# A change to a kernel

A Trainium2 kernel in raw Bass. Each change is traced through the code before it is run; then its result is given, and at the end why.

## The inputs

From the reference program:

~~~python
D_MODEL = 1024
BATCH = 1
SEQ = 256
DEPTH = 2
HEAD_DIM = 64
ROT_DIM = HEAD_DIM // 4
ROPE_THETA = 500000.0
NORM_EPS = 1e-6
Q_BLOCK = 128
D_FF = 2816
NEG_INF = -1e30
A_GROUPS = 4
A_CHUNK = 128
A_WIDTH = A_GROUPS * HEAD_DIM
B_HEADS = 12
B_KV_HEADS = 3
B_WIDTH = B_HEADS * HEAD_DIM
B_KV_WIDTH = B_KV_HEADS * HEAD_DIM
CMP_LEN = 32
CMP_STRIDE = 16
CMP_HIDDEN = 256
SLC_BLOCK = 64
SLC_TOPN = 8
WINDOW = 512
N_BRANCH = 3
FORCE_SCORE = 1e4
C_HEADS = 8
C_WIDTH = C_HEADS * HEAD_DIM
IDX_HEADS = 4
IDX_DIM = 32
IDX_ROT = IDX_DIM // 4
DSA_TOPK = 256
D_HEADS = 8
D_WIDTH = D_HEADS * HEAD_DIM
MOBA_BLOCK = 256
MOBA_TOPK = 3
EVEN_SPLITS = (2 * A_WIDTH, B_WIDTH) + (B_KV_WIDTH,) * 6 + (B_HEADS * N_BRANCH,)
ODD_SPLITS = (C_WIDTH, HEAD_DIM, HEAD_DIM, IDX_HEADS * IDX_DIM, IDX_DIM, IDX_HEADS, D_WIDTH, D_WIDTH, D_WIDTH)
EVEN_IN = sum(EVEN_SPLITS)
ODD_IN = sum(ODD_SPLITS)
MIX_OUT = A_WIDTH + B_WIDTH
N_EVEN = (DEPTH + 1) // 2
N_ODD = DEPTH // 2
DEPTH_2 = 1
def setup_inputs(seed=0):
    out = dict(first_inputs(seed))
    for name, value in second_inputs(seed + 1).items():
        if name != "x":
            out[name + "_2"] = value
    return out
def setup_inputs(seed=0):
    import zlib
    import numpy as np
    out = dict(_drawn_inputs(seed))
    spreads = {}
    factors = {'ev_cmp_pos_k': 4.312,
     'g_mix_2': 3.409,
     'w1_2': 3.445,
     'w2_2': 3.109,
     'a0_2': 3.999,
     'k_k_2': 62.1,
     'k_a_2': 2.902,
     'lnx_g_2': 58.16,
     'lnx_b_2': 40.218,
     'b_rgate_2': 34.49,
     'b_igate_2': 18.587,
     'g_ffn_2': 2.749,
     'b_rg_2': 6.04,
     'b_re_2': 27.786,
     'g_final_2': 28.014,
     'conv_b_2': 7.695,
     'b_ada_f_2': 3.105}
    for name, (base, spread) in spreads.items():
        noise = np.random.default_rng([zlib.crc32(name.encode()), seed]).standard_normal(out[name].shape)
        drawn = base * np.exp(spread * noise) if base else spread * noise
        out[name] = jnp.asarray(drawn.astype(out[name].dtype))
    for name, factor in factors.items():
        out[name] = (out[name] * factor).astype(out[name].dtype)
    return out
~~~

## The kernel

This version passes the check below. Parts that the changes do not touch are left out, as marked.

~~~python
from contextlib import ExitStack
import numpy as np
import concourse.bass as bass
from concourse import mybir
ALU = mybir.AluOpType
ACT = mybir.ActivationFunctionType
F32 = mybir.dt.float32
F32R = mybir.dt.float32r
I32 = mybir.dt.int32
U32 = mybir.dt.uint32
AX = mybir.AxisListType
P = 128
T = 256
D = 1024
NEG = -1e30
RING = 4
SLOT = 2048
SPLIT_TAGS = {a + b for a in ("f1_0", "f2_0", "f1_1", "f2_1", "moe") for b in "gud"} | {"evin", "odin", "win2"}
NAR = 30400
SRING = 5
UNITS = {"ffn": 11, "moe": 32}
def slot_order():
    o = []
    def units(tag, n):
        for u in range(n):
            o.extend([(tag + "g", u), (tag + "u", u), (tag + "d", u)])
    units("f1_0", 11)
    o.extend([("evin", g, a) for g in range(5) for a in range(2)])
    o.extend([("cmpk", 0), ("cmpk", 1), ("cmpv", 0), ("cmpv", 1)])
    o.extend([("evout", g) for g in range(4)])
    units("f2_0", 11)
    units("f1_1", 11)
    o.extend([("odin", g, a) for g in range(5) for a in range(2)])
    o.extend([("odout", g) for g in range(4)])
    units("f2_1", 11)
    o.extend([("ada", g) for g in range(32)])
    o.extend([("win2", g) for g in range(18)])
    o.extend([("pb", g) for g in range(2)] + [("pa", g) for g in range(2)])
    o.extend([("wout2", g) for g in range(4)])
    units("moe", 32)
    return o
COLS = [
# ... lines 43 to 50 left out
CONSTS = [
# ... lines 52 to 54 left out
def offsets(spec):
    at, out = 0, {}
    for n, w in spec:
        out[n] = (at, w)
        at += w
    return out, at
COFF, NCOL = offsets(COLS)
KOFF, NCON = offsets(CONSTS)
def const_array():
    a = np.zeros((P, NCON), np.float32)
    def put(n, v):
        o, w = KOFF[n]
        a[:v.shape[0], o:o + w] = v.reshape(v.shape[0], w)
# ... lines 68 to 93 left out
    def __init__(self, sem=None, val=None):
        self.sem, self.val, self.used = sem, val, False
class Prog:
    ENG = ("pe", "act", "dve", "pool", "sp")
    def __init__(self, nc, ctx):
        self.nc = nc
        self.q = {e: [] for e in self.ENG}
        self.sem = {e: ctx.enter_context(nc.semaphore("s_" + e)) for e in self.ENG}
        self.last = {e: None for e in self.ENG}
    def op(self, e, fn, after=(), chain=None):
        t = Tok(self.sem[e])
        after = [a for a in flat(after) if a is not None]
        if (chain if chain is not None else e in ("act", "dve", "pool")) and self.last[e] is not None:
            after.append(self.last[e])
        for a in after:
            a.used = True
        self.q[e].append((fn, after, t, 1))
        if fn is not None:
            self.last[e] = t
        return t
    def dma(self, e, fn, sem, val, after=()):
        t = Tok(sem, val)
        after = [a for a in flat(after) if a is not None]
        for a in after:
            a.used = True
        self.q[e].append((fn, after, t, 16))
        return t
# ... lines 121 to 143 left out
def flat(x):
    if x is None or isinstance(x, Tok):
        return [x] if x is not None else []
    out = []
    for y in x:
        out += flat(y)
    return out
def build(nc, W, S, K, XI, POS, OUT):
    with ExitStack() as ctx:
        def sb(name, shape, dt=F32):
            return ctx.enter_context(nc.sbuf_tensor(name, shape, dt))
# ... lines 155 to 158 left out
        cols = sb("cols", [P, NCOL])
        cons = sb("cons", [P, NCON])
        XT = sb("XT", [P, 8, T])
        SQ = sb("SQ", [P, 8, T])
        RS = sb("RS", [P, T])
        pos = sb("pos", [P, 2], I32)
        small = sb("small", [P, 512])
        with ExitStack() as c2:
            AR = c2.enter_context(nc.sbuf_tensor("AR", [P, NAR], F32))
        with ExitStack() as c2:
            HH = c2.enter_context(nc.sbuf_tensor("HH", [P, 8, T], F32R))
            HL = c2.enter_context(nc.sbuf_tensor("HL", [P, 8, T], F32R))
            AH = c2.enter_context(nc.sbuf_tensor("AH", [P, 4, T], F32R))
            AL = c2.enter_context(nc.sbuf_tensor("AL", [P, 4, T], F32R))
            AF = c2.enter_context(nc.sbuf_tensor("AF", [P, 4, T], F32))
            WGAP = c2.enter_context(nc.sbuf_tensor("WGAP", [P, NAR - 7168 - SRING * 4096], F32))
            WH = c2.enter_context(nc.sbuf_tensor("WH", [P, SRING, SLOT], F32R))
            WL = c2.enter_context(nc.sbuf_tensor("WL", [P, SRING, SLOT], F32R))
        ps = ctx.enter_context(nc.psum_tensor("ps", [P, 8, 512], F32))
        wsem = [ctx.enter_context(nc.semaphore(f"w{i}")) for i in range(RING)]
        isem = [ctx.enter_context(nc.semaphore(f"i{i}")) for i in range(5)]
        osem = ctx.enter_context(nc.semaphore("o"))
        def C(n, a=None, b=None):
            o, w = COFF[n]
            a, b = (0, w) if a is None else (a, b)
            return cols[:, o + a:o + b]
        def KC(n, a=None, b=None):
            o, w = KOFF[n]
            a, b = (0, w) if a is None else (a, b)
            return cons[:, o + a:o + b]
        ident = KC("ident")
        t_x = g.dma("act", lambda e: e.dma_start(XT[:, :, :], XI), isem[0], 16)
        t_k = g.dma("act", lambda e: e.dma_start(cons[:, :], K), isem[1], 16)
        t_c = g.dma("act", lambda e: e.dma_start(cols[:, :], S), isem[2], 16)
# ... lines 193 to 197 left out
        def load(after=()):
            n = st["load"]
            if n >= len(order):
                return
            st["load"] += 1
            freed[n] = g.dma("sp", lambda e, n=n: e.dma_start(ring[:, n % RING, :], W[n]),
                             wsem[n % RING], 16 * (n // RING + 1), after)
        for _ in range(RING):
            load()
        def take(key):
            n = st["take"]
            assert order[n] == key, (order[n], key)
            st["take"] += 1
            s = Slot()
            s.t, s.n = freed[n], n
            s.ap = ring[:, n % RING, :]
            return s
        read = {}
        def done(s, tok):
            read[s.n] = tok
            while st["load"] < len(order) and st["load"] - RING in read:
                load([read[st["load"] - RING]])
# ... lines 220 to 233 left out
        guard = [None]
        def split_upto():
            while sp_st["n"] < min(len(order_split), sp_st["on"]):
                n = sp_st["n"]
                if rprev[n] is not None and rprev[n] not in sread:
                    return
                i = order_split[n]
                if i != st["take"] or i not in freed:
                    return
                s = take(order[i])
                r = rpos[n]
                prev = sread.get(rprev[n])
                hs = []
                for q in range(4):
                    c = slice(q * 512, q * 512 + 512)
                    a = op("act", lambda e, c=c, r=r, s=s: e.activation(WH[:, r, c], s.ap[:, c], ACT.Copy), [s.t, prev, guard], chain=False)
                    b = op("dve", lambda e, c=c, r=r, s=s: e.tensor_tensor(WL[:, r, c], s.ap[:, c], WH[:, r, c].bitcast(F32), ALU.subtract),
                           [s.t, prev, guard, a], chain=False)
                done(s, b)
                stok[n] = b
                sp_st["n"] += 1
        class Pair:
            def __init__(self, h, l, n=None, t=None):
                self.h, self.l, self.n, self.t = h, l, n, t
            def view(self, f):
                return Pair(f(self.h), f(self.l), self.n, self.t)
        def enable(n_tags):
            sp_st["on"] = max([spos[i] for i in order_split if order[i][0] in n_tags]) + 1
            split_upto()
        def wtake(key):
            n = ssl.setdefault("n", 0)
            ssl["n"] = n + 1
            assert order[order_split[n]] == key, (key, order[order_split[n]])
            split_upto()
            r = rpos[n]
            return Pair(WH[:, r, :], WL[:, r, :], n, stok[n])
        def wdone(p, tok):
            sread[p.n] = tok
            split_upto()
        def mm3(out, A, B, start, stop, after=(), skip=False):
            op("pe", lambda e: e.matmul(out, A.h, B.h, start=start, stop=False, skip_group_check=skip), after)
            op("pe", lambda e: e.matmul(out, A.h, B.l, start=False, stop=False, skip_group_check=skip))
            return op("pe", lambda e: e.matmul(out, A.l, B.h, start=False, stop=stop, skip_group_check=skip))
        def mm(out, lhsT, rhs, start, stop, after=(), skip=False, tr=False):
            if tr:
                return op("pe", lambda e: e.transpose(out, lhsT, rhs), after)
            return op("pe", lambda e: e.matmul(out, lhsT, rhs, start=start, stop=stop, skip_group_check=skip), after)
        def tt(e, out, a, b, o, after=(), chain=None):
            return op(e, lambda q: q.tensor_tensor(out, a, b, o), after, chain)
        def ts(e, out, a, s1, s2, o0, o1=None, after=(), chain=None):
            if o1 is None:
                return op(e, lambda q: q.tensor_scalar(out, a, s1, None, o0), after, chain)
            return op(e, lambda q: q.tensor_scalar(out, a, s1, s2, o0, o1), after, chain)
        def rsq(out, a, after=(), pw=-0.5):
            x = act(out, a, ACT.Sqrt, [after, g.last["dve"]])
            if pw < 0:
                return op("dve", lambda q: q.reciprocal(out, out), [x])
            op("dve", None, [x], chain=False)
            return x
        def stt(out, a, s, b, o0, o1, after=(), chain=None):
            return op("dve", lambda q: q.scalar_tensor_tensor(out=out, in0=a, scalar=s, in1=b, op0=o0, op1=o1), after, chain)
        def act(out, a, f, after=(), chain=None, **kw):
            return op("act", lambda q: q.activation(out, a, f, **kw), after, chain)
        def cp(e, out, a, after=(), chain=None):
            if e == "act":
                return act(out, a, ACT.Copy, after, chain)
            return op(e, lambda q: q.tensor_copy(out, a), after, chain)
        bank = {i: [] for i in range(8)}
        def norm(gain, xtoks, eps, shift=None, gaintok=(), out=SQ, bk=7, outfree=(), split=True):
            tk = []
            for i in range(4):
                tk.append(act(SQ[:, 2 * i:2 * i + 2, :], XT[:, 2 * i:2 * i + 2, :], ACT.Square, [xtoks, t_k]))
            for k in range(8):
                m = mm(ps[:, bk, 0:T], KC("ones"), SQ[:, k, :], k == 0, k == 7, [tk[k // 2], bank[bk] if k == 0 else ()])
            a = ts("dve", RS[:, :], ps[:, bk, 0:T], 1.0 / D, eps, ALU.mult, ALU.add, [m])
            bank[bk] = [a]
            rsq(RS[:, :], RS[:, :], pw=-0.5)
            r = []
            for k in range(0, 8, 2):
                for kk in (k, k + 1):
                    x = stt(out[:, kk, :], XT[:, kk, :], gain[:, kk:kk + 1], RS[:, :], ALU.mult, ALU.mult, [t_c, gaintok, outfree], chain=kk == 0)
                    if shift is not None:
                        x = ts("dve", out[:, kk, :], out[:, kk, :], shift[:, kk:kk + 1], None, ALU.add, after=[gaintok, x], chain=False)
                if split:
                    y = cp("act", HH[:, k:k + 2, :], out[:, k:k + 2, :], [x, guard], chain=False)
                    z = tt("dve", HL[:, k:k + 2, :], out[:, k:k + 2, :], HH[:, k:k + 2, :].bitcast(F32), ALU.subtract, [y, guard], chain=False)
                    r += [(x, z)] * 2
                else:
                    r += [x] * 2
            return r
        HP = [Pair(HH[:, k, :], HL[:, k, :]) for k in range(8)]
        def units(tag, n, ht, scale_unit=None):
            firstw = [list(bank[b]) for b in range(4)]
            nb = 4 if scale_unit is None else 3
            used = {}
            readd = {}
            def down(u, j, wd, tok, last):
                m = None
                for d in range(8):
                    first = u == 0 and j == 0 and d % 2 == 0
                    m = mm3(ps[:, d // 2, (d % 2) * T:(d % 2) * T + T], wd.view(lambda w: w[:, j * 1024 + d * 128:j * 1024 + (d + 1) * 128]),
                            Pair(AH[:, (2 * u + j) % 4, :], AL[:, (2 * u + j) % 4, :]), first, last,
                            [wd.t, tok, firstw[d // 2] if first else ()], skip=True)
                readd[2 * u + j] = m
                if j == 1:
                    wdone(wd, m)
                return m
            pend = None
            wds = {}
            for u in range(n):
                wg, wu = wtake((tag + "g", u)), wtake((tag + "u", u))
                if scale_unit is not None and u == 0:
                    nextcw = scale_unit(0)
                for j in range(2):
                    i = 2 * u + j
                    b = 4 + i % nb
                    for k in range(8):
                        mm3(ps[:, b, 0:T], wg.view(lambda w: w[:, k * 256 + j * 128:k * 256 + j * 128 + 128]), HP[k], k == 0, k == 7,
                            [wg.t, ht[k], bank[b] if k == 0 else ()])
                    for k in range(8):
                        mu = mm3(ps[:, b, T:2 * T], wu.view(lambda w: w[:, k * 256 + j * 128:k * 256 + j * 128 + 128]), HP[k], k == 0, k == 7, [wu.t])
                    if j == 1:
                        wdone(wg, mu)
                        wdone(wu, mu)
                    si = i % 4
                    a = act(AF[:, si, :], ps[:, b, 0:T], ACT.Silu, [mu, used.get(i - 4), guard], chain=False)
                    x = tt("dve", AF[:, si, :], AF[:, si, :], ps[:, b, T:2 * T], ALU.mult, [a, mu], chain=False)
                    bank[b] = [x]
                    if scale_unit is not None:
                        x = tt("dve", AF[:, si, :], AF[:, si, :], nextcw[0], ALU.mult, [x, nextcw[1]], chain=False)
                        bank[7] = [x]
                    y = cp("act", AH[:, si, :], AF[:, si, :], [x, readd.get(i - 4)], chain=False)
                    z = tt("dve", AL[:, si, :], AF[:, si, :], AH[:, si, :].bitcast(F32), ALU.subtract, [y, readd.get(i - 4)], chain=False)
                    used[i] = z
                    if pend is not None:
                        m = down(*pend, False)
                    if scale_unit is not None and j == 1 and u + 1 < n:
                        nextcw = scale_unit(u + 1)
                    if j == 0:
                        wds[u] = wtake((tag + "d", u))
                    pend = (u, j, wds[u], z)
            return down(*pend, True)
        def ffn(tag, gain, xtoks):
            ht = norm(gain, xtoks, 1e-6)
            m = units(tag, 11, ht)
            r = []
            for b in range(4):
                xv = XT[:, 2 * b:2 * b + 2, :].rearrange("p a t -> p (a t)")
                x = stt(xv, ps[:, b, :], 0.5, xv, ALU.mult, ALU.add, [m], chain=False)
                bank[b] = [x]
                r.append(x)
            return r
        def proj_tok(tag, ncol, Z, ht, free=()):
            r = []
            for gi in range(5):
# ... lines 389 to 405 left out
        def proj_out(tag, O, otoks, xin):
            OT = SQ
            tks = {}
            for n in range(4):
                b = n
                for q in range(4):
                    th, k = divmod(4 * n + q, 8)
                    m = mm(ps[:, b, q * 128:(q + 1) * 128], O[:, th, k * 128:(k + 1) * 128], ident, 1, 1,
                           [otoks, bank[b] if q == 0 else ()], tr=True)
                th, k0 = divmod(4 * n, 8)
                x = cp("act" if n % 2 else "dve", OT[:, k0:k0 + 4, th * 128:(th + 1) * 128],
                       ps[:, b, :].rearrange("p (k t) -> p k t", k=4), [m], chain=False)
                bank[b] = [x]
                tks[n] = x
            r = []
            for gi in range(4):
                s = take((tag, gi))
                w = s.ap.rearrange("p (k n) -> p k n", k=8)
                b = 4 + gi
                for j in range(2):
                    for k in range(8):
                        m = mm(ps[:, b, j * T:(j + 1) * T], w[:, k, j * 128:(j + 1) * 128], OT[:, k, :], k == 0, k == 7,
                               [s.t, list(tks.values()), bank[b] if k == 0 and j == 0 else ()])
                done(s, m)
                xv = XT[:, 2 * gi:2 * gi + 2, :].rearrange("p a t -> p (a t)")
                x = tt("dve", xv, ps[:, b, :], xv, ALU.add, [m], chain=False)
                bank[b] = [x]
                r.append(x)
            return r
        posf = small[:, 0:2]
        ang = small[:, 16:32]
        kk_ = small[:, 32:48]
# ... lines 438 to 440 left out
        for th in range(2):
            ts("dve", ang[:, th * 8:(th + 1) * 8], KC("inv"), posf[:, th:th + 1], None, ALU.mult, after=[t_k])
        MAGIC = 12582912.0
# ... lines 444 to 451 left out
        PI = 3.1415925
# ... lines 453 to 475 left out
        def ev():
            evn[0] += 1
            return "act" if evn[0] % 2 else "dve"
        def headT(Z, c0, nh, dst, after, banks, hd=64):
# ... lines 480 to 492 left out
        def attention(items, SB, PT, stats, maskof, finish):
            n = len(items)
            stage = {}
            def s_stage(i):
                br, th, heads, qT, kT, V, deps = items[i]
                nk = 128 * (th + 1)
                b0 = 2 * (i % 2)
                sview = ps[:, b0:b0 + 2, :].rearrange("p b n -> p (b n)")[:, 0:4 * nk]
                for q, h in enumerate(heads):
                    for kb in range(th + 1):
                        m = mm(sview[:, q * nk + kb * 128:q * nk + kb * 128 + 128], qT(h)[:, th, :], kT(h)[:, kb, :], True, True,
                               [deps, bank[b0] if q == 0 else (), bank[b0 + 1] if q == 0 else ()])
                sbv = SB[:, i % 2, 0:4 * nk].rearrange("p (h k) -> p h k", h=4)
                mk, mt = maskof(br, th)
                mk = mk.unsqueeze(1).broadcast_to([P, 4, nk])
                x = stt(sbv, sview.rearrange("p (h k) -> p h k", h=4), 0.125, mk, ALU.mult, ALU.add,
                        [m, mt, stage.get(("pt", i - 2))])
                bank[b0] = bank[b0 + 1] = [x]
                mx = stats[:, i, 0:4]
                op("dve", lambda e: e.tensor_reduce(mx, sbv, AX.X, ALU.max))
                y = ts("dve", mx, mx, -1.0, None, ALU.mult)
                for q in range(4):
                    z = act(sbv[:, q, :], sbv[:, q, :], ACT.Exp, [y], chain=False, bias=stats[:, i, q:q + 1],
                            accum_out=stats[:, i, 4 + q:5 + q])
                w = op("dve", lambda e: e.reciprocal(stats[:, i, 8:12], stats[:, i, 4:8]), [z])
                stage[("e", i)] = z
                stage[("r", i)] = w
            def o_stage(i):
                br, th, heads, qT, kT, V, deps = items[i]
                nk = 128 * (th + 1)
                sbv = SB[:, i % 2, 0:4 * nk].rearrange("p (h k) -> p h k", h=4)
                ob = 6 + i % 2
                blk = [(q, kb) for q in range(4) for kb in range(th + 1)]
                ptk = []
                for c in range(0, len(blk), 4):
                    b = 4 + (c // 4)
                    for w, (q, kb) in enumerate(blk[c:c + 4]):
                        m = mm(ps[:, b, w * 128:(w + 1) * 128], sbv[:, q, kb * 128:(kb + 1) * 128], ident, 1, 1,
                               [stage[("e", i)], bank[b] if w == 0 else ()], tr=True)
                    x = cp("act" if c else "dve", PT[:, i % 2, c * 128:c * 128 + 512], ps[:, b, :], [m, stage.get(("o", i - 2))], chain=False)
                    bank[b] = [x]
                    ptk.append(x)
                stage[("pt", i)] = m
                for q, h in enumerate(heads):
                    for kb in range(th + 1):
                        w = blk.index((q, kb))
                        m = mm(ps[:, ob, q * 64:(q + 1) * 64], PT[:, i % 2, w * 128:(w + 1) * 128], V(h, kb),
                               kb == 0, kb == th, [ptk, bank[ob] if q == 0 and kb == 0 else ()])
                stage[("o", i)] = m
                x = finish(i, items[i], ps[:, ob, 0:256].rearrange("p (h d) -> p h d", h=4), stats[:, i, 8:12], [m, stage[("r", i)]])
                bank[ob] = [x]
                return x
            s_stage(0)
            for i in range(n):
                if i + 1 < n:
                    s_stage(i + 1)
                last = o_stage(i)
            return last
        def carve(*segs):
            segs = [list(x) for x in segs]
            def get(n):
                for sg_ in segs:
                    if sg_[1] - sg_[0] >= n:
                        sg_[0] += n
                        return AR[:, sg_[0] - n:sg_[0]]
                raise AssertionError((n, segs))
            return get
        RB = NAR - SRING * 4096
        enable({"f1_0d", "evin"})
        xt = ffn("f1_0", C("n1_0"), [t_x])
        ht = norm(C("nm_0"), xt, 1e-6)
        get = carve((4096, RB))
        Z = get(2 * 2468).rearrange("p (a n) -> p a n", a=2)
        get = carve((0, 2048), (RB, NAR), (2048, 4096))
        O = get(2 * 1024).rearrange("p (a n) -> p a n", a=2)
        zt = proj_tok("evin", 2468, Z, ht)
        QN = get(3072)[0:64, :].rearrange("p (a h t) -> p a h t", a=2, h=12)
# ... lines 570 to 590 left out
        blk = get(2 * 16 * 45).rearrange("p (w l h n) -> p w l h n", w=2, l=16, h=3)
# ... lines 592 to 618 left out
        KCT = get(48)[0:64, 0:45]
# ... lines 620 to 622 left out
        bank[4] = [tkc]
# ... lines 624 to 628 left out
        VB = get(3 * 256).rearrange("p (g r d) -> p g r d", g=3, r=4)
        op("dve", lambda e: e.memset(VB, 0.0))
        for gi in range(3):
# ... lines 632 to 634 left out
        for gi in range(3):
            for r in range(4):
                tvb = cp("dve", VB[32 * r:32 * r + 32, gi, r, :], ps[32 * r:32 * r + 32, 5, gi * 64:(gi + 1) * 64], [m])
        bank[5] = [tvb]
        tmp = get(2 * 576)
        trq = rope(Z, 512, 18, 64, 8, tmp, [zt_all, tqn])
        QT = get(3072)[0:64, :].rearrange("p (a h t) -> p a h t", a=2, h=12)
        KT = get(2 * 3 * 2 * 128)[0:64, :].rearrange("p (a h t) -> p a h t", a=2, h=6)
        tq = headT(Z, 512, 12, QT, trq, [0, 1])
        tk = headT(Z, 1280, 6, KT, trq, [2, 3])
# ... lines 645 to 701 left out
        SB = SQ[:, :, :].rearrange("p (a b) t -> p a (b t)", a=2)
        PT = get(2048).rearrange("p (a n) -> p a n", a=2)
        stats = small[:, 200:344].rearrange("p (i n) -> p i n", n=12)
        otmp = get(256).rearrange("p (h d) -> p h d", h=4)
        items = []
        for br in range(2):
# ... lines 708 to 714 left out
        def fin_even(i, item, o, r, after):
            br, th, heads = item[0], item[1], item[2]
            tt("dve", r, r, gv[:, th, heads[0]:heads[0] + 4, 1 + br], ALU.mult, after)
            y = tt("dve", otmp, o, r.unsqueeze(2).broadcast_to([P, 4, 64]), ALU.mult)
            z = Ob[:, th, heads[0]:heads[0] + 4, :]
            fin_last[0] = tt("dve", z, z, otmp, ALU.add)
            return y
# ... lines 722 to 725 left out
        xt = proj_out("evout", O, [fin_last[0]], xt)
        enable({"f1_1d", "odin"})
        xt = ffn("f2_0", C("n2_0"), xt)
        xt = ffn("f1_1", C("n1_1"), xt)
        ht = norm(C("nm_1"), xt, 1e-6)
        get = carve((4096, RB))
        Z = get(2 * 2340).rearrange("p (a n) -> p a n", a=2)
        get = carve((0, 2048), (RB, NAR), (2048, 4096))
        O = get(2 * 1024).rearrange("p (a n) -> p a n", a=2)
# ... lines 735 to 739 left out
        IT = get(2 * 5 * 128)[0:32, :].rearrange("p (a h t) -> p a h t", a=2, h=5)
        ti = headT(Z, 2176, 5, IT, r1, [0, 1], hd=32)
        QT = get(2 * 17 * 128)[0:64, :].rearrange("p (a h t) -> p a h t", a=2, h=17)
        tq = headT(Z, 0, 17, QT, r2, [2, 3])
        KT = get(2 * 8 * 128)[0:64, :].rearrange("p (a h t) -> p a h t", a=2, h=8)
        tk = headT(Z, 1088, 8, KT, r2, [4, 5])
        wi = small[:, 104:112].rearrange("p (a h) -> p a h", a=2)
        twi = ts("dve", wi, Z[:, :, 2336:2340], 0.5, None, ALU.mult)
        MS = get(384)
# ... lines 749 to 752 left out
        for th in range(2):
# ... lines 754 to 774 left out
        SB = SQ[:, :, :].rearrange("p (a b) t -> p a (b t)", a=2)
        PT = get(2048).rearrange("p (a n) -> p a n", a=2)
        items = []
        for br in (1, 0):
# ... lines 779 to 788 left out
        def fin_odd(i, item, o, r, after):
            br, th, heads = item[0], item[1], item[2]
            h0 = heads[0] + 8 * br
            fin_last[0] = tt("dve", Oh[:, th, h0:h0 + 4, :], o, r.unsqueeze(2).broadcast_to([P, 4, 64]), ALU.mult, after)
            return fin_last[0]
        attention(items, SB, PT, stats,
                  lambda br, th: (KC("madd%d" % th), t_k) if br else ((MS[:, 0:128] if th == 0 else MS[:, 128:384]), mtok), fin_odd)
        guard[0] = [fin_last[0], g.last["pe"], g.last["act"], g.last["dve"]]
        enable({"f2_1d"})
        xt = proj_out("odout", O, [fin_last[0]], xt)
        xt = ffn("f2_1", C("n2_1"), xt)
        xt = norm(C("nf"), xt, 1e-6, out=XT, split=False)
        MOD = small[:, 344:408]
        cs = small[:, 408:416]
        t0 = act(cs, C("c"), ACT.Silu, [t_c])
        for gi in range(32):
            s = take(("ada", gi))
            w = s.ap.rearrange("p (k n) -> p k n", k=8)
            for j in range(2):
                for k in range(8):
                    m = mm(ps[:, 6, 2 * gi + j:2 * gi + j + 1], w[:, k, j * 128:(j + 1) * 128], cs[:, k:k + 1], k == 0, k == 7,
                           [s.t, t0, bank[6] if gi == 0 and j == 0 and k == 0 else ()])
            done(s, m)
        tmod = tt("dve", MOD, ps[:, 6, 0:64], C("b_ada"), ALU.add, [m])
        bank[6] = [tmod]
        gm = small[:, 416:440]
        for n, (gn, o) in enumerate((("g_mix", 8), ("g_ffn", 32), ("g_final", 56))):
            tgm = stt(gm[:, 8 * n:8 * n + 8], MOD[:, o:o + 8], 1.0, C(gn), ALU.add, ALU.mult)
        ht = norm(gm[:, 0:8], xt, 1e-6, shift=MOD[:, 0:8], gaintok=[tgm, tmod])
        enable({"win2"})
        get = carve((4096, RB + 4096))
        RKV = get(12 * T).rearrange("p (c t) -> p c t", c=12)
        XG = get(8 * T + 12)
        XB = XG[:, 0:4 * (T + 3)].rearrange("p (c t) -> p c t", c=4)
        GB = XG[:, 4 * (T + 3):8 * T + 12].rearrange("p (c t) -> p c t", c=4)
        SG = get(16 * T).rearrange("p (c t) -> p c t", c=16)
        tz = op("pool", lambda e: e.memset(XB[:, :, 0:3], 0.0), [xt])
        pj = []
        for gi in range(18):
# ... lines 828 to 843 left out
                x = act(SG[:, c - 20:c - 18, :], pv, ACT.Sigmoid, [m], chain=False)
            bank[b] = [x]
            pj.append(x)
        get = carve((0, 4096), (RB + 4096 - 692, NAR))
        MG = get(2048).rearrange("p (c t) -> p c t", c=8)
        XX = get(2048).rearrange("p (i t) -> p i t", i=16)
        DX = AR[:, NAR - 2048:NAR].rearrange("p (c t) -> p c t", c=8)
# ... lines 851 to 854 left out
        LW = get(4 * T).rearrange("p (c t) -> p c t", c=4)
        AI = get(4 * T).rearrange("p (c t) -> p c t", c=4)
        GG_ = get(4 * T).rearrange("p (c t) -> p c t", c=4)
# ... lines 858 to 887 left out
        DX = SQ
# ... lines 889 to 905 left out
        XC = get(4 * T).rearrange("p (c t) -> p c t", c=4)
# ... lines 907 to 910 left out
        GR, GI = xm[:, 0:4, :], xm[:, 4:8, :]
# ... lines 912 to 923 left out
        A_, U_ = XB[:, :, 0:T], RKV
        B_ = DX[:, 0:4, :]
# ... lines 926 to 935 left out
        YB = GB
        tyb = tt("dve", YB, XC, GB, ALU.mult)
        def proj_p(tag, Y, ytok, half, acc, b0):
            for gi in range(2):
                s = take((tag, gi))
# ... lines 941 to 961 left out
        for q in range(3):
            X = RKV[:, 4 * q:4 * q + 4, :]
# ... lines 964 to 976 left out
        bank[4] = bank[5] = [x]
# ... lines 978 to 986 left out
        BN = XC
        x = tt("dve", BN, pv, Vr, ALU.mult, [m])
        bank[4] = bank[5] = [x]
        ts("dve", LW, LW, -float(np.exp(-0.5)), None, ALU.mult, after=[outs[0]])
        CU = DX[:, 0:4, :]
# ... lines 992 to 994 left out
        PP = xm[:, 4:8, :]
# ... lines 996 to 1003 left out
        BT = AI
# ... lines 1005 to 1011 left out
        TM = {}
# ... lines 1013 to 1027 left out
        SA = d4.rearrange("p c t -> p (c t)").rearrange("p (j h v) -> p j h v", j=2, h=8)
        UT = Rr.rearrange("p c t -> p (c t)").rearrange("p (q c v) -> p q c v", q=4, c=4)
        GM = get(16 * 512).rearrange("p (i n) -> p i n", i=16)
# ... lines 1031 to 1043 left out
        TN = XG[:, 0:2048].rearrange("p (i t) -> p i t", i=16)
# ... lines 1045 to 1090 left out
        AV = TN[:, 0:8, :].rearrange("p n t -> p (n t)").rearrange("p (i v) -> p i v", i=16)
# ... lines 1092 to 1099 left out
        WT = XX[:, 0:8, :].rearrange("p (c j) t -> p c j t", c=4)
# ... lines 1101 to 1158 left out
        Y = RKV[:, 0:4, :]
# ... lines 1160 to 1162 left out
        Y2 = RKV[:, 4:8, :]
        def headsum(src, after, b0=4):
            for c in range(4):
                m = mm(ps[:, b0 + c // 2, (c % 2) * T:(c % 2) * T + T], KC("bones"), src[:, c, :], True, True, [after, bank[b0 + c // 2] if c % 2 == 0 else ()])
            return m
        m = headsum(Y, [x])
        x = stt(Y, pv, -1.0 / 64, Y, ALU.mult, ALU.add, [m])
        bank[4] = bank[5] = [x]
# ... lines 1171 to 1173 left out
        bank[4] = bank[5] = [x]
# ... lines 1175 to 1184 left out
        for gi in range(4):
# ... lines 1186 to 1198 left out
        xt = r
        ht = norm(gm[:, 8:16], xt, 1e-6, shift=MOD[:, 24:32], gaintok=[tgm], outfree=[m])
        get = carve((7168, RB))
        LG = get(2 * 36).rearrange("p (a n) -> p a n", a=2)
        for th in range(2):
# ... lines 1204 to 1207 left out
        bank[4] = bank[5] = [x]
# ... lines 1209 to 1221 left out
        for gi in range(1, 4):
# ... lines 1223 to 1226 left out
        EW = get(80).rearrange("p (a n) -> p a n", a=2)
        op("dve", lambda e: e.memset(EW, -3e38))
        EL = EW[:, :, 0:32].rearrange("p a (g e) -> p a g e", g=4)
# ... lines 1230 to 1248 left out
        for a in range(2):
            m = mm(ps[0:32, 6, a * 128:(a + 1) * 128], ELf[:, a, :], ident, 1, 1, [x, bank[6] if a == 0 else ()], tr=True)
        CW = get(T)
        tcw = cp("dve", CW[0:32, :], ps[0:32, 6, 0:T], [m])
        bank[6] = [tcw]
        def scale_unit(u):
            o = 0
            m = mm(ps[:, 7, o:o + T], ident[0:32, u:u + 1].broadcast_to([32, 128]), CW[0:32, :], True, True,
                   [tcw, bank[7]])
            return ps[:, 7, o:o + T], m
        m = units("moe", 32, ht, scale_unit)
        r = []
        for c in range(8):
            x = stt(XT[:, c, :], ps[:, c // 2, (c % 2) * T:(c % 2) * T + T], MOD[:, 40 + c:41 + c], XT[:, c, :], ALU.mult, ALU.add, [m], chain=False)
            r.append(x)
            bank[c // 2] = [x]
        ht = norm(gm[:, 16:24], r, 1e-6, shift=MOD[:, 48:56], gaintok=[tgm], outfree=[m], split=False)
        for n in range(4):
            to = g.dma("sp", lambda e, n=n: e.dma_start(OUT[:, 2 * n:2 * n + 2, :], SQ[:, 2 * n:2 * n + 2, :]), osem, 16 * (n + 1), [ht[2 * n + 1]])
        op("sp", lambda e: e.wait_ge(osem, 64) and None, [])
        assert st["take"] == len(order)
        block = ctx.enter_context(nc.Block())
        g.emit(block)
def pack_weights(i):
    def units(tag, wg, wu, wd):
        n = wd.shape[0] // 256 if wd.ndim == 2 else wd.shape[0]
        for u in range(n):
            if wd.ndim == 2:
                gg, uu, dd = wg[:, 256 * u:256 * u + 256], wu[:, 256 * u:256 * u + 256], wd[256 * u:256 * u + 256]
            else:
                gg, uu, dd = wg[u], wu[u], wd[u]
            out[(tag + "g", u)] = kcols(gg)
            out[(tag + "u", u)] = kcols(uu)
            out[(tag + "d", u)] = kcols(dd)
    def kcols(w):
        k = w.shape[0] // 128
        return w.reshape(k, 128, w.shape[1]).transpose(1, 0, 2).reshape(128, -1)
# ... lines 1286 to 1302 left out
        for gi in range(5):
# ... lines 1304 to 1310 left out
        for gi in range(m.shape[1] // 256):
            out[(tag, gi)] = kcols(m[:, 256 * gi:256 * gi + 256])
    for tag, m in (("pa", i["p_a_2"][0]), ("pb", i["p_b_2"][0])):
        for gi in range(2):
# ... lines 1315 to 1317 left out
    W = np.empty((len(order), P, SLOT), np.float32)
# ... lines 1319 to 1323 left out
    def put(n, v):
        o, w = COFF[n]
        a[:v.shape[0], o:o + w] = v.reshape(v.shape[0], w)
    def col(v):
        return v.reshape(-1, P).T
# ... lines 1329 to 1366 left out
def kernel(**inputs):
# ... lines 1368 to 1376 left out
    args = [nc.dram_tensor(n, a.shape, mybir.dt.from_np(a.dtype), kind="ExternalInput").ap() for n, a in arrays.items()]
    out = nc.dram_tensor("out_0", (P, 8, T), F32, kind="ExternalOutput").ap()
# ... lines 1379 to 1383 left out
~~~

## The check

Each version is built for the chip and then run in the instruction-level simulator with its race detector on. The run must end, and the outputs must be finite and agree with the reference within bounds. A version can fail by a data race, a semaphore race, a deadlock, NaN or inf, wrong values, a read of memory that it has not written, or a refusal by the build. The simulator fills memory that was never written with NaN and refuses most reads of bytes that still belong to an earlier tile. The race detector takes semaphore waits and drains, with what follows from them, as order. Queue order serves between TensorE's matmuls and transposes, except in the row-tile case below; on another engine it does not order a compute instruction's write after an earlier compute instruction's read, whatever the distance. It also counts as data races, when nothing orders them, two engines on one PSUM bank and 32-partition quadrant, reads included; two matmuls from different row tiles of one tiling mode into one bank and quadrant; and two Pool instructions in which different Q7 cores both read or both write the same 16 partitions, the cores being counted from each operand's start partition. A wait on an engine's compute instruction covers its earlier compute instructions. Most reads of SBUF or PSUM bytes last written under another tensor's name are refused, padding included.

## Change 1, to the kernel above

~~~diff
--- before.py
+++ after.py
@@ -15,15 +15,20 @@
 NEG = -1e30
 RING = 4
 SLOT = 2048
+ADA_IN = ("f2_0", "f1_1", "f2_1")
 SPLIT_TAGS = {a + b for a in ("f1_0", "f2_0", "f1_1", "f2_1", "moe") for b in "gud"} | {"evin", "odin", "win2"}
-NAR = 30400
+NAR = 30000
 SRING = 5
 UNITS = {"ffn": 11, "moe": 32}
 def slot_order():
     o = []
+    ada = [0]
     def units(tag, n):
         for u in range(n):
             o.extend([(tag + "g", u), (tag + "u", u), (tag + "d", u)])
+            if tag in ADA_IN and ada[0] < 32:
+                o.append(("ada", ada[0]))
+                ada[0] += 1
     units("f1_0", 11)
     o.extend([("evin", g, a) for g in range(5) for a in range(2)])
     o.extend([("cmpk", 0), ("cmpk", 1), ("cmpv", 0), ("cmpv", 1)])
@@ -33,7 +38,7 @@
     o.extend([("odin", g, a) for g in range(5) for a in range(2)])
     o.extend([("odout", g) for g in range(4)])
     units("f2_1", 11)
-    o.extend([("ada", g) for g in range(32)])
+    assert ada[0] == 32
     o.extend([("win2", g) for g in range(18)])
     o.extend([("pb", g) for g in range(2)] + [("pa", g) for g in range(2)])
     o.extend([("wout2", g) for g in range(4)])
@@ -163,6 +168,7 @@
         RS = sb("RS", [P, T])
         pos = sb("pos", [P, 2], I32)
         small = sb("small", [P, 512])
+        acc = sb("acc", [P, 2, 256])
         with ExitStack() as c2:
             AR = c2.enter_context(nc.sbuf_tensor("AR", [P, NAR], F32))
         with ExitStack() as c2:
@@ -298,16 +304,41 @@
             if e == "act":
                 return act(out, a, ACT.Copy, after, chain)
             return op(e, lambda q: q.tensor_copy(out, a), after, chain)
+        MOD = small[:, 344:408]
+        warm = small[:, 488:489]
+        cs = small[:, 408:416]
+        t_cs = act(cs, C("c"), ACT.Silu, [t_c])
+        ada_free = {}
+        def ada_sum(gi):
+            s = take(("ada", gi))
+            w = s.ap.rearrange("p (k n) -> p k n", k=8)
+            a = acc[:, gi % 2, :]
+            x = ts("dve", a, w[:, 0, :], cs[:, 0:1], None, ALU.mult, after=[s.t, t_cs, ada_free.get(gi - 2)], chain=False)
+            for k in range(1, 8):
+                x = stt(a, w[:, k, :], cs[:, k:k + 1], a, ALU.mult, ALU.add, [x], chain=False)
+            done(s, x)
+            return x
+        def ada_out(gi, x):
+            for j in range(2):
+                m = mm(ps[:, 7, j:j + 1], acc[:, gi % 2, j * 128:(j + 1) * 128], KC("ones", 0, 1), True, True, [x, bank[7]])
+            ada_free[gi] = m
+            y = tt("dve", MOD[:, 2 * gi:2 * gi + 2], ps[:, 7, 0:2], C("b_ada", 2 * gi, 2 * gi + 2), ALU.add, [m], chain=False)
+            bank[7] = [y]
+            return y
         bank = {i: [] for i in range(8)}
-        def norm(gain, xtoks, eps, shift=None, gaintok=(), out=SQ, bk=7, outfree=(), split=True):
+        sqread = [None]
+        def norm(gain, xtoks, eps, shift=None, gaintok=(), out=SQ, bk=7, outfree=(), split=True, nextf=ACT.Silu):
             tk = []
             for i in range(4):
-                tk.append(act(SQ[:, 2 * i:2 * i + 2, :], XT[:, 2 * i:2 * i + 2, :], ACT.Square, [xtoks, t_k]))
+                xd = xtoks[len(xtoks) // 4 * (i + 1) - 1] if len(xtoks) >= 4 else xtoks
+                tk.append(act(SQ[:, 2 * i:2 * i + 2, :], XT[:, 2 * i:2 * i + 2, :], ACT.Square, [xd, t_k, sqread], chain=i == 0))
+            act(warm, KC("ones", 0, 1), ACT.Sqrt, chain=False)
             for k in range(8):
                 m = mm(ps[:, bk, 0:T], KC("ones"), SQ[:, k, :], k == 0, k == 7, [tk[k // 2], bank[bk] if k == 0 else ()])
             a = ts("dve", RS[:, :], ps[:, bk, 0:T], 1.0 / D, eps, ALU.mult, ALU.add, [m])
             bank[bk] = [a]
             rsq(RS[:, :], RS[:, :], pw=-0.5)
+            act(warm, KC("ones", 0, 1), nextf, chain=False)
             r = []
             for k in range(0, 8, 2):
                 for kk in (k, k + 1):
@@ -322,22 +353,25 @@
                     r += [x] * 2
             return r
         HP = [Pair(HH[:, k, :], HL[:, k, :]) for k in range(8)]
+        adan, ada_x, t_mod = [0], [None], [None]
         def units(tag, n, ht, scale_unit=None):
             firstw = [list(bank[b]) for b in range(4)]
-            nb = 4 if scale_unit is None else 3
+            nb = 3 if scale_unit is None else 2
             used = {}
             readd = {}
             def down(u, j, wd, tok, last):
-                m = None
+                per = {}
                 for d in range(8):
                     first = u == 0 and j == 0 and d % 2 == 0
                     m = mm3(ps[:, d // 2, (d % 2) * T:(d % 2) * T + T], wd.view(lambda w: w[:, j * 1024 + d * 128:j * 1024 + (d + 1) * 128]),
                             Pair(AH[:, (2 * u + j) % 4, :], AL[:, (2 * u + j) % 4, :]), first, last,
                             [wd.t, tok, firstw[d // 2] if first else ()], skip=True)
+                    if d % 2:
+                        per[d // 2] = m
                 readd[2 * u + j] = m
                 if j == 1:
                     wdone(wd, m)
-                return m
+                return per
             pend = None
             wds = {}
             for u in range(n):
@@ -361,7 +395,7 @@
                     bank[b] = [x]
                     if scale_unit is not None:
                         x = tt("dve", AF[:, si, :], AF[:, si, :], nextcw[0], ALU.mult, [x, nextcw[1]], chain=False)
-                        bank[7] = [x]
+                        bank[6 + u % 2] = [x]
                     y = cp("act", AH[:, si, :], AF[:, si, :], [x, readd.get(i - 4)], chain=False)
                     z = tt("dve", AL[:, si, :], AF[:, si, :], AH[:, si, :].bitcast(F32), ALU.subtract, [y, readd.get(i - 4)], chain=False)
                     used[i] = z
@@ -371,7 +405,17 @@
                         nextcw = scale_unit(u + 1)
                     if j == 0:
                         wds[u] = wtake((tag + "d", u))
+                        if ada_x[0] is not None:
+                            t_mod[0] = ada_out(*ada_x[0])
+                            ada_x[0] = None
+                    elif tag in ADA_IN and adan[0] < 32:
+                        ada_x[0] = (adan[0], ada_sum(adan[0]))
+                        adan[0] += 1
+                        split_upto()
                     pend = (u, j, wds[u], z)
+            if ada_x[0] is not None:
+                t_mod[0] = ada_out(*ada_x[0])
+                ada_x[0] = None
             return down(*pend, True)
         def ffn(tag, gain, xtoks):
             ht = norm(gain, xtoks, 1e-6)
@@ -379,7 +423,7 @@
             r = []
             for b in range(4):
                 xv = XT[:, 2 * b:2 * b + 2, :].rearrange("p a t -> p (a t)")
-                x = stt(xv, ps[:, b, :], 0.5, xv, ALU.mult, ALU.add, [m], chain=False)
+                x = stt(xv, ps[:, b, :], 0.5, xv, ALU.mult, ALU.add, [m[b]], chain=False)
                 bank[b] = [x]
                 r.append(x)
             return r
@@ -427,6 +471,7 @@
                         m = mm(ps[:, b, j * T:(j + 1) * T], w[:, k, j * 128:(j + 1) * 128], OT[:, k, :], k == 0, k == 7,
                                [s.t, list(tks.values()), bank[b] if k == 0 and j == 0 else ()])
                 done(s, m)
+                sqread[0] = m
                 xv = XT[:, 2 * gi:2 * gi + 2, :].rearrange("p a t -> p (a t)")
                 x = tt("dve", xv, ps[:, b, :], xv, ALU.add, [m], chain=False)
                 bank[b] = [x]
@@ -499,9 +544,8 @@
                 b0 = 2 * (i % 2)
                 sview = ps[:, b0:b0 + 2, :].rearrange("p b n -> p (b n)")[:, 0:4 * nk]
                 for q, h in enumerate(heads):
-                    for kb in range(th + 1):
-                        m = mm(sview[:, q * nk + kb * 128:q * nk + kb * 128 + 128], qT(h)[:, th, :], kT(h)[:, kb, :], True, True,
-                               [deps, bank[b0] if q == 0 else (), bank[b0 + 1] if q == 0 else ()])
+                    m = mm(sview[:, q * nk:(q + 1) * nk], qT(h)[:, th, :], kT(h)[:, 0:th + 1, :], True, True,
+                           [deps, bank[b0] if q == 0 else (), bank[b0 + 1] if q == 0 else ()])
                 sbv = SB[:, i % 2, 0:4 * nk].rearrange("p (h k) -> p h k", h=4)
                 mk, mt = maskof(br, th)
                 mk = mk.unsqueeze(1).broadcast_to([P, 4, nk])
@@ -511,17 +555,15 @@
                 mx = stats[:, i, 0:4]
                 op("dve", lambda e: e.tensor_reduce(mx, sbv, AX.X, ALU.max))
                 y = ts("dve", mx, mx, -1.0, None, ALU.mult)
+                yield
                 for q in range(4):
                     z = act(sbv[:, q, :], sbv[:, q, :], ACT.Exp, [y], chain=False, bias=stats[:, i, q:q + 1],
                             accum_out=stats[:, i, 4 + q:5 + q])
-                w = op("dve", lambda e: e.reciprocal(stats[:, i, 8:12], stats[:, i, 4:8]), [z])
                 stage[("e", i)] = z
-                stage[("r", i)] = w
-            def o_stage(i):
+            def t_stage(i):
                 br, th, heads, qT, kT, V, deps = items[i]
                 nk = 128 * (th + 1)
                 sbv = SB[:, i % 2, 0:4 * nk].rearrange("p (h k) -> p h k", h=4)
-                ob = 6 + i % 2
                 blk = [(q, kb) for q in range(4) for kb in range(th + 1)]
                 ptk = []
                 for c in range(0, len(blk), 4):
@@ -529,24 +571,34 @@
                     for w, (q, kb) in enumerate(blk[c:c + 4]):
                         m = mm(ps[:, b, w * 128:(w + 1) * 128], sbv[:, q, kb * 128:(kb + 1) * 128], ident, 1, 1,
                                [stage[("e", i)], bank[b] if w == 0 else ()], tr=True)
-                    x = cp("act" if c else "dve", PT[:, i % 2, c * 128:c * 128 + 512], ps[:, b, :], [m, stage.get(("o", i - 2))], chain=False)
+                    x = cp("dve" if c else "act", PT[:, i % 2, c * 128:c * 128 + 512], ps[:, b, :], [m, stage.get(("o", i - 2))], chain=False)
                     bank[b] = [x]
                     ptk.append(x)
                 stage[("pt", i)] = m
+                stage[("pe", i)] = ptk
+            def o_stage(i):
+                br, th, heads, qT, kT, V, deps = items[i]
+                ob = 6 + i % 2
+                ptk = stage[("pe", i)]
+                blk = [(q, kb) for q in range(4) for kb in range(th + 1)]
                 for q, h in enumerate(heads):
                     for kb in range(th + 1):
                         w = blk.index((q, kb))
                         m = mm(ps[:, ob, q * 64:(q + 1) * 64], PT[:, i % 2, w * 128:(w + 1) * 128], V(h, kb),
                                kb == 0, kb == th, [ptk, bank[ob] if q == 0 and kb == 0 else ()])
                 stage[("o", i)] = m
-                x = finish(i, items[i], ps[:, ob, 0:256].rearrange("p (h d) -> p h d", h=4), stats[:, i, 8:12], [m, stage[("r", i)]])
+                w = op("dve", lambda e: e.reciprocal(stats[:, i, 8:12], stats[:, i, 4:8]), [stage[("e", i)]])
+                x = finish(i, items[i], ps[:, ob, 0:256].rearrange("p (h d) -> p h d", h=4), stats[:, i, 8:12], [m, w])
                 bank[ob] = [x]
                 return x
-            s_stage(0)
-            for i in range(n):
-                if i + 1 < n:
-                    s_stage(i + 1)
-                last = o_stage(i)
+            for i in range(-1, n + 1):
+                sg_ = s_stage(i + 1) if i + 1 < n else iter(())
+                next(sg_, None)
+                if 0 <= i < n:
+                    t_stage(i)
+                next(sg_, None)
+                if i >= 1:
+                    last = o_stage(i - 1)
             return last
         def carve(*segs):
             segs = [list(x) for x in segs]
@@ -798,23 +850,10 @@
         xt = proj_out("odout", O, [fin_last[0]], xt)
         xt = ffn("f2_1", C("n2_1"), xt)
         xt = norm(C("nf"), xt, 1e-6, out=XT, split=False)
-        MOD = small[:, 344:408]
-        cs = small[:, 408:416]
-        t0 = act(cs, C("c"), ACT.Silu, [t_c])
-        for gi in range(32):
-            s = take(("ada", gi))
-            w = s.ap.rearrange("p (k n) -> p k n", k=8)
-            for j in range(2):
-                for k in range(8):
-                    m = mm(ps[:, 6, 2 * gi + j:2 * gi + j + 1], w[:, k, j * 128:(j + 1) * 128], cs[:, k:k + 1], k == 0, k == 7,
-                           [s.t, t0, bank[6] if gi == 0 and j == 0 and k == 0 else ()])
-            done(s, m)
-        tmod = tt("dve", MOD, ps[:, 6, 0:64], C("b_ada"), ALU.add, [m])
-        bank[6] = [tmod]
         gm = small[:, 416:440]
         for n, (gn, o) in enumerate((("g_mix", 8), ("g_ffn", 32), ("g_final", 56))):
-            tgm = stt(gm[:, 8 * n:8 * n + 8], MOD[:, o:o + 8], 1.0, C(gn), ALU.add, ALU.mult)
-        ht = norm(gm[:, 0:8], xt, 1e-6, shift=MOD[:, 0:8], gaintok=[tgm, tmod])
+            tgm = stt(gm[:, 8 * n:8 * n + 8], MOD[:, o:o + 8], 1.0, C(gn), ALU.add, ALU.mult, [t_mod[0]])
+        ht = norm(gm[:, 0:8], xt, 1e-6, shift=MOD[:, 0:8], gaintok=[tgm, t_mod[0]])
         enable({"win2"})
         get = carve((4096, RB + 4096))
         RKV = get(12 * T).rearrange("p (c t) -> p c t", c=12)
@@ -844,7 +883,7 @@
                 x = act(SG[:, c - 20:c - 18, :], pv, ACT.Sigmoid, [m], chain=False)
             bank[b] = [x]
             pj.append(x)
-        get = carve((0, 4096), (RB + 4096 - 692, NAR))
+        get = carve((0, 4096), (4096 + 36 * T + 12, NAR))
         MG = get(2048).rearrange("p (c t) -> p c t", c=8)
         XX = get(2048).rearrange("p (i t) -> p i t", i=16)
         DX = AR[:, NAR - 2048:NAR].rearrange("p (c t) -> p c t", c=8)
@@ -1252,17 +1291,17 @@
         tcw = cp("dve", CW[0:32, :], ps[0:32, 6, 0:T], [m])
         bank[6] = [tcw]
         def scale_unit(u):
-            o = 0
-            m = mm(ps[:, 7, o:o + T], ident[0:32, u:u + 1].broadcast_to([32, 128]), CW[0:32, :], True, True,
-                   [tcw, bank[7]])
-            return ps[:, 7, o:o + T], m
+            b = 6 + u % 2
+            m = mm(ps[:, b, 0:T], ident[0:32, u:u + 1].broadcast_to([32, 128]), CW[0:32, :], True, True,
+                   [tcw, bank[b]])
+            return ps[:, b, 0:T], m
         m = units("moe", 32, ht, scale_unit)
         r = []
         for c in range(8):
-            x = stt(XT[:, c, :], ps[:, c // 2, (c % 2) * T:(c % 2) * T + T], MOD[:, 40 + c:41 + c], XT[:, c, :], ALU.mult, ALU.add, [m], chain=False)
+            x = stt(XT[:, c, :], ps[:, c // 2, (c % 2) * T:(c % 2) * T + T], MOD[:, 40 + c:41 + c], XT[:, c, :], ALU.mult, ALU.add, [m[c // 2]], chain=False)
             r.append(x)
             bank[c // 2] = [x]
-        ht = norm(gm[:, 16:24], r, 1e-6, shift=MOD[:, 48:56], gaintok=[tgm], outfree=[m], split=False)
+        ht = norm(gm[:, 16:24], r, 1e-6, shift=MOD[:, 48:56], gaintok=[tgm], split=False)
         for n in range(4):
             to = g.dma("sp", lambda e, n=n: e.dma_start(OUT[:, 2 * n:2 * n + 2, :], SQ[:, 2 * n:2 * n + 2, :]), osem, 16 * (n + 1), [ht[2 * n + 1]])
         op("sp", lambda e: e.wait_ge(osem, 64) and None, [])
~~~

### Trace

1. The diff, hunk by hunk.
- `slot_order`: 32 `ada` slots move to after `d` of each unit of f2_0, f1_1, f2_1. `NAR` becomes 30000.
- `acc`: new, [P,2,256].
- `MOD`, `cs` move to the front; `warm`, `ada_sum` (DVE) and `ada_out` (PE, bank 7, DVE) are new.
- `norm`: per-pair waits, `sqread`, two warm activations.
- `units`: `nb` 3 or 2, `down` returns a dict per bank, ada calls.
- `ffn`, `proj_out`: `m[b]`, `sqread`.
- `attention`: merged score matmul, generator, three-stage loop.
- Old ada block goes; gm waits on `t_mod`; carve bound is rewritten.
- `scale_unit` alternates banks 6 and 7; the final norm loses `outfree`.

2. Space. `RB` = 30000-20480 = 9520. `Z` needs 4936 of 9520-4096 = 5424, which fits. RKV+XG+SG = 3072+2060+4096 = 9228 of 9520, ending at 13324. The new bound 4096+36*256+12 = 13324 equals the old 9920+4096-692. WGAP is 2352, positive. `NAR`-`RB` is still 20480, so the attention carves are unchanged. The win2 second segment loses 400 columns; its printed gets (LW, AI, GG_, XC, GM) reach 25612, and others are left out. SBUF grows by 2048-1600 = 448 bytes; the sizes of `cols` and `cons` are left out.

3. Does `take` meet the slots in order? Unit u of f2_0 takes g, u, then d at j=0, and `ada_sum` at j=1. An early `split_upto` stops at ada by `if i != st["take"] ... return`. After ada, `split_upto` can take g(u+1): its predecessor five split slots back (taking the ring as cyclic; the rpos lines are left out) is u(u-1), done. For u(u+1) it is d(u-1), released by the `down` at j=0. Loads: slot n needs n-4 in `read`; four slots per unit means the same kind of slot one unit earlier, done. Counts: 11+11+10 = 32; at f2_1 u=10 both sides stop at 32. Every wait names something earlier in program order, so no cycle forms.

4. Is `acc` protected? `ada_sum(gi)` starts after `ada_free.get(gi - 2)`. At gi=0,1 that is None and the buffers are fresh. At gi=2, `ada_out(0)` was emitted at j=0 of the unit following ada 0, so the token exists. The seven DVE steps after the first each wait on `[x]`, which the Trainium skill's VectorE page makes necessary, since the DRAIN does not make a same-engine read safe. `done(s, x)` frees the ring slot after the last read. Across FFNs, the flush before the last `down` clears `ada_x`.

5. Arithmetic: acc[p,n] = sum over k of w[p,k,n]*cs[p,k]; the matmul by a ones column sums over p. `norm` uses the same ones with 1/D afterwards, so they are 1. Columns 2gi and 2gi+1 match the old placement. Both matmuls use start=True in bank 7, but neither accumulates, and clearing bits leaves data. Later writers wait on `bank[7] = [y]`; `nb = 3` keeps units in 4..6. `b_ada` reaches DVE through t_cs, which waited t_c.

6. `cs` now lives through both attentions, and MOD through the odd one. Other printed uses of `small` are 0:2, 16:48, 104:112, 200:344, 416:440 (gm) and 488:489 (`warm`); stats is 12 items times 12, ending exactly at 344. Some uses of `small`, and of the Python name `cs`, could lie in left-out lines.

7. Norm: can square 0 overwrite SQ under a reader? After `proj_out`, gi=1..3 matmuls still read SQ when xt[0] is ready; `sqread[0] = m`, last set at gi=3, closes it. After an FFN, xt[0] follows a PE instruction later than all norm matmuls, and a DVE instruction later than the HL subtracts; HH copies on ACT are covered by `chain=i == 0`. Squares 1..3 sit behind that wait on the same queue. With 8 tokens, indices 1,3,5,7 match pairs. After wout2 the reader of that loop is left out; MG has the fitting size, and `outfree=[m]` suits HH lying over MG. If it read SQ there would be a race, but no printed line shows that.

8. `warm` is written twice by ACT. Between them `rsq`'s activation is chained to `last["act"]`, which is the first warm; the second is covered by the next norm's chained square. `cons` is ready since square 0 waited t_k.

9. `down` returns per[0..3], each the last matmul (d odd) into that bank. The residual read of bank 0 overlaps PE writes to banks 1..3 only. MoE uses `m[c // 2]`. The final norm writes SQ, which units never reads, so dropping `outfree` is harmless.

10. Scale banks: u=0 uses 6 after tcw; unit 1 uses 7 after `bank[7]`. `scale_unit(2)` is emitted at u=1, j=1, on bank 6, whose entry is the multiply of u=0, j=1. Products use banks 4 and 5. At u=31 none follows. This holds.

11. Merged score matmul: th=1 gives nk=256, so q=0,1 fill bank b0 and q=2,3 bank b0+1; none crosses. rhs is [64,2,128], out [128,256], equal in count and order. Whether the builder wants equal ranks the Trainium skill does not say; the hardware operand is a strided pattern along the partition.

12. Attention loop by hand. i=-1: scores(0), exp(0). i=0: scores(1), T(0), exp(1). i=1: scores(2), T(1), exp(2), O(0). i=n-1: T(n-1), O(n-2). i=n: O(n-1). Does scores(2) overwrite SB slot 0 early? `stage.get(("pt", 0))` was set at i=0. Does T(2) overwrite PT slot 0? `("o", 0)` was set at i=1. At a middle trip, i=5: scores(6) waits pt 4 and T(5) waits o 3, both present. The reciprocal waits the last exp, which covers the earlier three. Banks 0-3, 4-5 and 6-7 each carry a token. Lambdas capture per-call locals, so the generator does not mix items.

13. gm waits `t_mod[0]`, the last DVE write to MOD; earlier ones are covered. The removed block had the only other ada takes, so `st["take"] == len(order)` holds.

14. Nothing printed breaks. The riskiest new access is square 0 writing SQ while `proj_out` matmuls still read it, closed by `sqread[0] = m`. What remains uncertain is left-out use of `small` or of the smaller carve, and the matmul's rank mismatch. The forecast is that the version passes.

Verdict before the run: it passes the check (chance of passing: 80 in 100).

### Result

The version passed the check.

## Why change 1 passed

A near version failed with a data race:

~~~text
RaceCondition: Single-core race (core 0)
WRITE(SQ) without proper synchronization with prior op READ(SQ) which is PE instruction #2293, but this WRITE is only synchronized with PE instructions through #2284.
Prior Instruction I-2468 :  PE Matmult out=[dt.float32@ps_set+3840:[[4096, 128], [1, 256]]] in=[dt.float32@SQ_set:[[2048, 128], [1, 256]], dt.float32@ring_set+4224:[[8192, 128], [1, 128]]] start_tensor_calc=True stop_tensor_calc=False tile_size=(128, 128) tile_position=(0, 0) 
[cut]
~~~

From that version to this one:

~~~diff
--- before.py
+++ after.py
@@ -169,4 +169,5 @@
         pos = sb("pos", [P, 2], I32)
         small = sb("small", [P, 512])
+        acc = sb("acc", [P, 2, 256])
         with ExitStack() as c2:
             AR = c2.enter_context(nc.sbuf_tensor("AR", [P, NAR], F32))
@@ -307,5 +308,4 @@
         warm = small[:, 488:489]
         cs = small[:, 408:416]
-        acc = sb("acc", [P, 2, 256])
         t_cs = act(cs, C("c"), ACT.Silu, [t_c])
         ada_free = {}
@@ -327,9 +327,10 @@
             return y
         bank = {i: [] for i in range(8)}
+        sqread = [None]
         def norm(gain, xtoks, eps, shift=None, gaintok=(), out=SQ, bk=7, outfree=(), split=True, nextf=ACT.Silu):
             tk = []
             for i in range(4):
                 xd = xtoks[len(xtoks) // 4 * (i + 1) - 1] if len(xtoks) >= 4 else xtoks
-                tk.append(act(SQ[:, 2 * i:2 * i + 2, :], XT[:, 2 * i:2 * i + 2, :], ACT.Square, [xd, t_k], chain=i == 0))
+                tk.append(act(SQ[:, 2 * i:2 * i + 2, :], XT[:, 2 * i:2 * i + 2, :], ACT.Square, [xd, t_k, sqread], chain=i == 0))
             act(warm, KC("ones", 0, 1), ACT.Sqrt, chain=False)
             for k in range(8):
@@ -471,4 +472,5 @@
                                [s.t, list(tks.values()), bank[b] if k == 0 and j == 0 else ()])
                 done(s, m)
+                sqread[0] = m
                 xv = XT[:, 2 * gi:2 * gi + 2, :].rearrange("p a t -> p (a t)")
                 x = tt("dve", xv, ps[:, b, :], xv, ALU.add, [m], chain=False)
@@ -882,5 +884,5 @@
             bank[b] = [x]
             pj.append(x)
-        get = carve((0, 4096), (RB + 4096 - 692, NAR))
+        get = carve((0, 4096), (4096 + 36 * T + 12, NAR))
         MG = get(2048).rearrange("p (c t) -> p c t", c=8)
         XX = get(2048).rearrange("p (i t) -> p i t", i=16)
~~~

Most exposed is the loosened wait in `norm`. Before the change the squares waited on all of `xtoks`, so after `proj_out` all four adds, and through them all four groups of matmuls, were finished before SQ was rewritten. Now `xd` picks one token of four: of the adds, square 0 waits only for `xt[0]`, so matmuls of later groups may still read `OT = SQ`. `sqread[0] = m`, left at gi=3, and `sqread` in the square's waits restore the order.

The near version lacks both lines. Its message names a PE read of SQ into `ps_set+3840`, which is bank 7, columns 256 on: `b = 4 + gi` with gi=3, j=1. `ring_set+4224` is slot 2, offset 128, so k=0. Slot 2 fits evout gi=3 (slot 50), so the writer is likely square 0 of the following f2_0 norm; the message is cut before naming it. Its wait reached only #2284, nine short of #2293. If only matmuls are counted there, the eight between are gi=3, j=0, so #2284 is the last matmul of gi=2. That fits the printed order: `enable({"f1_1d", "odin"})` puts the split copies of slots 51 to 53 on ACT before square 0, and the load of slot 53 waits for the last matmul of gi=2 through `done`. So at this norm only gi=3 was left exposed; `emit` and the `rpos` lines are left out.

The rule comes from the message: a write must be synchronised with the earlier read. The Trainium skill says engines run in parallel and order only through semaphores.

On a chip. No chip run of this version is shown, and a pass in the simulator leaves that open.

The trace in hindsight. The forecast was right. Step 7 decided it: it asked whether square 0 could overwrite SQ under the gi=1..3 matmuls and closed it with `sqread[0] = m`; the near run's read, in gi=3, is one of those. Steps 2, 6 and 7 left open the smaller carve, other uses of `small`, and the wout2 reader; step 11 left the unequal ranks open. The pass settles these for the build and simulator only. Step 3 rested on an assumed cyclic ring, its `rpos` lines being left out.

To carry over. When a wait on a whole list of results is narrowed to one element, list the other orders the full list gave, here that every `proj_out` matmul had read SQ, and check that each still follows from the element kept or has its own token.
